# A change to a kernel

A Trainium2 kernel in Tile. Each change is traced through the code before it is run; then its result is given, and at the end why.

## The inputs

From the reference program:

~~~python
D_MODEL = 1024
BATCH = 1
SEQ = 1024
DEPTH = 2
GRID_W = 64
CTX_LEN = 256
N_HEADS = 4
HEAD_DIM = 64
V_DIM = 2 * HEAD_DIM
QK_WIDTH = N_HEADS * 2 * HEAD_DIM
ATTN_WIDTH = N_HEADS * V_DIM
SSM_WIDTH = D_MODEL // 4
SSM_P = 16
SSM_G = SSM_WIDTH // SSM_P
SSM_N = 64
FNET_WIDTH = D_MODEL // 4
FNET_G = 4
FNET_C = FNET_WIDTH // FNET_G
MIX_WIDTH = ATTN_WIDTH + SSM_WIDTH + FNET_WIDTH
IN_WIDTH = 2 * QK_WIDTH + ATTN_WIDTH + SSM_WIDTH + FNET_WIDTH
D_FF = 4 * D_MODEL
Q_BLOCK = 128
ROPE_BASE = 10000.0
EPS = 1e-6
kernel_name = 'hybrid_diffattn_s5_fnet_dit_block'
~~~

The reference program's inputs, by name, type and shape:

~~~text
x: float32 [1, 1024, 1024]
c: float32 [1, 1024]
ctx: float32 [1, 256, 1024]
c_ctx: float32 [1024]
w_mod: float32 [2, 1024, 6144]
b_mod: float32 [2, 6144]
g_norm1: float32 [2, 1024]
w_in: float32 [2, 1024, 2048]
g_qnorm: float32 [2, 64]
g_knorm: float32 [2, 64]
lam_q1: float32 [2, 64]
lam_k1: float32 [2, 64]
lam_q2: float32 [2, 64]
lam_k2: float32 [2, 64]
g_subln: float32 [2, 128]
ssm_a_re: float32 [2, 2, 16, 64]
ssm_a_im: float32 [2, 2, 16, 64]
ssm_log_dt: float32 [2, 2, 16]
ssm_b_re: float32 [2, 2, 16, 64, 16]
ssm_b_im: float32 [2, 2, 16, 64, 16]
ssm_c_re: float32 [2, 2, 16, 16, 64]
ssm_c_im: float32 [2, 2, 16, 16, 64]
ssm_d: float32 [2, 256]
w_glu: float32 [2, 256, 256]
b_glu: float32 [2, 256]
w_fnet: float32 [2, 4, 64, 64]
w_out: float32 [2, 1024, 1024]
g_norm2: float32 [2, 1024]
w_ff1: float32 [2, 1024, 4096]
w_ff2: float32 [2, 4096, 1024]
~~~

## The kernel

This version passes the check below. Parts that the changes do not touch are left out, as marked.

~~~python
import math
from itertools import chain
from contextlib import ExitStack, contextmanager, nullcontext
import numpy as np
import concourse.bacc as bacc
import concourse.bass as bass
import concourse.tile as tile
from concourse import mybir
from concourse.bass_utils import run_bass_kernel_spmd
from concourse.masks import make_identity
F32 = mybir.dt.float32
F32R = mybir.dt.float32r
BF16 = mybir.dt.bfloat16
I32 = mybir.dt.int32
AF = mybir.ActivationFunctionType
ALU = mybir.AluOpType
AX = mybir.AxisListType
DEPTH = 2
D = 1024
SEQ = 1024
CTX = 256
TOK = SEQ + CTX
NH = 4
DH = 64
SG = 16
SN = 64
SP = 16
NCH = TOK // 8
FF = 4096
EPS = 1e-6
KD = D // 128
GROUPS = ((0, 512), (512, 512), (1024, 256))
_INS = ('x', 'c', 'ctx', 'c_ctx', 'w_mod', 'b_mod', 'g_norm1', 'w_in', 'g_qnorm', 'g_knorm',
# ... lines 34 to 39 left out
    row = (t // 64).astype(np.float32)[..., None]
# ... lines 41 to 58 left out
class Block:
    def __init__(self, ctx, tc, io, out):
        self.tc, self.nc, self.io, self.out = tc, tc.nc, io, out
        self.pools = {}
        self.n = 0
        self.smtag = 'sm'
        ctx.enter_context(self.scope(cst=1, psm=1, s5=16, kv=4, w4=8, r2=3, t2=4))
        self.pools['pd'] = ctx.enter_context(tc.tile_pool(name='pd', bufs=1, space=bass.MemoryType.DRAM))
    @contextmanager
    def scope(self, psum=None, **bufs):
        old = dict(self.pools)
        with ExitStack() as ctx:
            for n, b in bufs.items():
                self.pools[n] = ctx.enter_context(self.tc.tile_pool(name=self.nm(n + '_'), bufs=b, reuse_waits='tile'))
            for n, b in (psum or {}).items():
                self.pools[n] = ctx.enter_context(self.tc.tile_pool(
                    name=self.nm(n + '_'), bufs=b, space=bass.MemoryType.PSUM, reuse_waits='tile'))
            yield
        self.pools = old
    def dense(self, f, **bufs):
        return self.scope(psum={'b': 8 - f, 'f': f}, **bufs)
    def nm(self, s):
        self.n += 1
        return f'{s}{self.n}'
    def tl(self, pool, shape, dt=F32):
        return self.pools[pool].tile(list(shape), dt, tag=pool, name=self.nm(pool + '_t'))
    def s5(self, shape, dt=F32):
        return self.tl('s5', shape, dt)
    def w4(self, shape, dt=F32):
        return self.tl('w4', shape, dt)
    def r2(self, shape=(128, 512), dt=F32):
        return self.tl('r2', shape, dt)
    def t2(self, shape=(128, 512), dt=F32):
        return self.tl('t2', shape, dt)
    def bg(self, shape, dt=F32):
        return self.tl('bg', shape, dt)
    def pb(self, shape=(128, 512)):
        return self.tl('b', shape)
    def pf(self, shape=(128, 512)):
        return self.tl('f' if 'f' in self.pools else 'b', shape)
    def psmall(self, shape, tag, bufs, dt=F32):
        return self.pools['psm'].tile(list(shape), dt, tag=tag, name=self.nm(tag), bufs=bufs)
    def sm(self, cols, dt=F32):
        return self.psmall([128, 32], self.smtag, 5, dt)[:, 0:cols]
    def c1(self, shape, name, dt=F32):
        return self.pools['cst'].tile(list(shape), dt, tag=name, name=self.nm(name))
    def dram(self, shape, name):
        return self.pools['pd'].tile(list(shape), F32, tag=name, name=name)
    def rsqrt(self, x, y, n):
        self.nc.gpsimd.tensor_tensor(y, x, self.mhalf[:, 0:n], ALU.pow)
    def exp_exact(self, out, x, n):
        v = self.nc.vector
        k, r, p = (self.sm(n) for _ in range(3))
        e = self.sm(n, I32)
        v.tensor_scalar(r, x, -87.0, 88.7, ALU.max, ALU.min)
        v.tensor_scalar(k, r, 1.4426950408889634, 12582912.0, ALU.mult, ALU.add)
        v.tensor_scalar(k, k, -12582912.0, None, ALU.add)
# ... lines 116 to 122 left out
    def cmul(self, eng, o, a, b, t):
        eng.tensor_tensor(t[0], a[0], b[0], ALU.mult)
        eng.tensor_tensor(t[1], a[1], b[1], ALU.mult)
        eng.tensor_tensor(t[2], a[0], b[1], ALU.mult)
        eng.tensor_tensor(t[3], a[1], b[0], ALU.mult)
        eng.tensor_tensor(o[0], t[0], t[1], ALU.subtract)
        eng.tensor_tensor(o[1], t[2], t[3], ALU.add)
    def split(self, raw, h, l, eng=None):
        self.nc.scalar.copy(h, raw)
        (eng or self.nc.vector).tensor_tensor(l, raw, h, ALU.subtract)
    def load_raw(self):
        nc, io = self.nc, self.io
        dma = nc.sync.dma_start
        scr = self.bg((128, 11, 32))
        ab = self.bg((32, 2, 128))
        rows = self.bg((128, 128))
        bm = self.bg((96, 128))
        small = []
# ... lines 141 to 143 left out
        for l in range(2):
            for d in range(2):
                small.append((scr[d * 64:d * 64 + 64, 2, l * 16:l * 16 + 16], io['ssm_log_dt'][l, d:d + 1].to_broadcast([64, 16])))
        small.append((rows[0:8], io['c'].rearrange('o (k p) -> (o k) p', p=128)))
        small.append((rows[8:16], io['c_ctx'].rearrange('(k p) -> k p', p=128)))
        o = 16
        for n, m in (('g_norm1', 16), ('g_norm2', 16), ('b_glu', 4)):
            small.append((rows[o:o + m], io[n].rearrange('l (k p) -> (l k) p', p=128)))
            o += m
        small.append((rows[52:54], io['g_subln']))
        small.append((bm, io['b_mod'].rearrange('l (k p) -> (l k) p', p=128)))
        xv = io['x'].rearrange('o (c i) d -> (o c) i d', i=8)
        cv = io['ctx'].rearrange('o (c i) d -> (o c) i d', i=8)
        raw = []
        for t in range(10):
# ... lines 159 to 165 left out
            for a, b in small[t * 2:t * 2 + 2]:
                dma(a, b)
        return raw, rows, bm, scr, ab
    def setup(self, rows, bm):
        nc, io = self.nc, self.io
        self.idn = self.c1([128, 128], 'idn')
# ... lines 172 to 176 left out
        th = self.bg((16, 128))
        nc.scalar.activation(th, rows[0:16], AF.Tanh, scale=0.5)
        nc.vector.scalar_tensor_tensor(rows[0:16], th, 1.0, rows[0:16], ALU.add, ALU.mult)
        p = self.pb((128, 54))
        nc.tensor.transpose(p, rows[0:54], self.idn[0:54, 0:54])
        self.vc = self.c1([128, 54], 'vc')
        nc.vector.tensor_copy(self.vc, p)
# ... lines 184 to 195 left out
        self.am = [[self.c1([128, KD, 2], f'am{l}{j}') for j in range(2)] for l in range(DEPTH)]
        self.XD = self.dram([KD, 128, TOK], 'XD')
        self.MD = self.dram([KD, 128, TOK], 'MD')
        self.QD = self.dram([10, 2, 128, 512], 'QD')
        self.KD = self.dram([NH, 2, 128, TOK], 'KD')
        self.UF = self.dram([TOK, 512], 'UF')
        self.HD = self.dram([SG, SP, 8, NCH], 'HD')
        self.PD = [self.dram([8, 128, 2, 4, 128], f'PD{l}') for l in range(DEPTH)]
# ... lines 204 to 208 left out
    def lambdas(self):
# ... lines 210 to 215 left out
        for j in range(2):
            nc.vector.tensor_tensor(pr[:, j], lam[:, 2 * j], lam[:, 2 * j + 1], ALU.mult)
        s = self.sm(4)
        nc.vector.reduce_sum(s.rearrange('p (j l) -> p j l', j=2), pr, axis=AX.X)
        e = self.sm(4)
        self.exp_exact(e, s, 4)
        self.nlam = self.c1([128, 2], 'nlam')
# ... lines 223 to 227 left out
    def xtiles(self):
        t = [self.tl('kv', [128, 2, TOK]) for _ in range(4)]
        return [t[k // 2][:, k % 2] for k in range(KD)]
    def load_x(self, raws):
        nc, io = self.nc, self.io
        X = self.xtiles()
        ssq = self.c1([128, 10], 'ssq0')
        rb = []
        for g, (s, w) in enumerate(GROUPS):
            nt = w // 128
            raw = raws[g * 4:g * 4 + nt]
            for t, r in enumerate(raw):
                jk = self.tl('qk', [128, D], BF16)
                nc.scalar.activation(jk, r, AF.Square, accum_out=ssq[:, g * 4 + t:g * 4 + t + 1])
            for k in range(KD):
                p = self.pb()
# ... lines 244 to 247 left out
                else:
                    nc.scalar.copy(X[k][:, s:s + w], p[:, :w])
        ms, rs = self.sm(10), self.sm(10)
        nc.vector.tensor_scalar(ms, ssq, 1.0 / D, EPS, ALU.mult, ALU.add)
        self.rsqrt(ms, rs, 10)
# ... lines 253 to 255 left out
    def mod_apply(self, l, j0, nb, pv):
# ... lines 257 to 262 left out
        for m, gn in ((1, self.gn1), (4, self.gn2)):
            lo, hi = max(j0, m * 8), min(j0 + nb, m * 8 + 8)
            if lo < hi:
                nc.vector.scalar_tensor_tensor(self.am[l][m // 4][:, lo - m * 8:hi - m * 8], self.mod[l][:, lo:hi, :], 1.0,
                                               gn[:, l, lo - m * 8:hi - m * 8].unsqueeze(2).to_broadcast([128, hi - lo, 2]),
                                               ALU.add, ALU.mult)
    def mod_first(self, l):
# ... lines 270 to 277 left out
        for b in range(2):
            ps = [self.pf((4, 512)) for _ in range(2)]
            for k in range(KD):
# ... lines 281 to 287 left out
                nc.scalar.copy(w[0], raw)
                (nc.gpsimd if k % 3 == 1 and b * KD + k < 13 else nc.vector).tensor_tensor(w[1], raw, w[0], ALU.subtract)
                for j in range(2):
                    for e in range(2):
                        nc.tensor.matmul(ps[j], cs[:, k], w[e][:, j * 512:j * 512 + 512],
                                         start=(k == 0 and e == 0), stop=(k == KD - 1 and e == 1))
            pt = self.pb((128, 8, 4))
            for j in range(2):
# ... lines 296 to 299 left out
            self.mod_apply(l, b * 8, 8, pt)
    def mod_rest(self, l, blocks, wt, at, dve, n=512, gate=False):
        nc, io = self.nc, self.io
        nb = n // 128
        def reduce(b, acc):
            if gate:
                r = self.sm(8).rearrange('p (i v) -> p i v', v=2)
                for v in range(2):
                    p = self.pf((128, 4, 128))
                    for i in range(nb):
                        nc.tensor.transpose(p[:, i], acc[v][:, i * 128:i * 128 + 128], self.idn)
                    nc.vector.reduce_sum(r[:, :, v], p, axis=AX.X)
                self.mod_apply(l, b * nb, nb, r)
                return
            p = self.pf((128, nb, 2))
            for i in range(nb):
                for v in range(2):
                    nc.tensor.matmul(p[:, i, v:v + 1], acc[v][:, i * 128:i * 128 + 128], self.ones[:, 0:1],
                                     start=(i + v == 0), stop=(i + v == nb), skip_group_check=True)
            self.mod_apply(l, b * nb, nb, p)
        prev = None
        for b in blocks:
            if n < 512 and prev is not None:
                reduce(*prev)
                prev = None
            acc = [at([128, n]) for _ in range(2)]
            for k in range(KD):
                w = wt([128, n])[:, 0:n]
                with self.tc.issue_after(self.fetched.ins) if gate else nullcontext():
                    nc.sync.dma_start(w, io['w_mod'][l, k * 128:(k + 1) * 128, b * n:(b + 1) * n])
                for v in range(2):
# ... lines 331 to 341 left out
                if k % 2 == 1:
                    yield
                if prev is not None and k == 3:
                    reduce(*prev)
                    prev = None
# ... lines 347 to 353 left out
        def load(i):
            b, hf = bursts[i]
            ws = []
            for q in range(4):
                w = self.tl('t2' if i % 2 else ('r2', 'r2', 'r2', 'mw')[q], [128, 512])
                nc.sync.dma_start(w, io['w_mod'][l, (hf * 4 + q) * 128:(hf * 4 + q + 1) * 128, b * 512:b * 512 + 512])
                ws.append(w)
            return ws
# ... lines 362 to 381 left out
    def norm_rb(self, rs, w):
        nc = self.nc
        dg = self.t2()
        for t in range(w // 128):
            nc.vector.tensor_scalar(dg[:, t * 128:(t + 1) * 128], self.idn, rs[:, t:t + 1], None, ALU.mult)
        rb = self.pb()
        nc.tensor.matmul(rb[:, :w], self.ones, dg[:, :w], start=True, stop=True)
        return rb
    def norm_stats(self, X, s, w):
# ... lines 391 to 405 left out
        for t in range(nt):
            nc.tensor.matmul(ps[:, t:t + 1], acc[0][:, t * 128:(t + 1) * 128], self.ones[:, 0:1],
                             start=(t == 0), stop=(t == nt - 1), skip_group_check=True)
        ms, rs = self.sm(nt), self.sm(nt)
        nc.vector.tensor_scalar(ms, ps, 1.0 / D, EPS, ALU.mult, ALU.add)
        self.rsqrt(ms, rs, nt)
        yield
        yield self.norm_rb(rs, w)
    def norm(self, X, H, L, s, w, A, B):
        for rb in self.norm_stats(X, s, w):
            yield
        self.norm_apply(X, H, L, s, w, rb[:, :w], A, B)
        yield
    def norm_apply(self, X, H, L, s, w, rb, A, B):
        nc = self.nc
        v = 0 if s < SEQ else 1
        for k in range(KD):
            t = self.t2()
            nc.vector.scalar_tensor_tensor(t[:, :w], X[k][:, s:s + w], A[:, k, v:v + 1], rb, ALU.mult, ALU.mult)
            nc.scalar.activation(H[k][:, s:s + w], t[:, :w], AF.Identity, bias=B[:, k, v:v + 1])
            if k in (1, 4):
                nc.scalar.activation(t[:, :w], t[:, :w], AF.Identity, bias=B[:, k, v:v + 1])
                nc.gpsimd.tensor_tensor(L[k][:, s:s + w], t[:, :w], H[k][:, s:s + w], ALU.subtract)
            else:
                nc.vector.scalar_tensor_tensor(L[k][:, s:s + w], t[:, :w], B[:, k, v:v + 1], H[k][:, s:s + w],
                                               ALU.add, ALU.subtract)
    def norm1(self, X, rb):
        with self.tc.high_priority():
            self.mod_first(0)
        H, L = self.pairs()
        for s, w in ((0, 256), (256, 256), (512, 512), (1024, 256)):
            o = s % 512
            self.norm_apply(X, H, L, s, w, rb[s // 512][:, o:o + w], self.am[0][0], self.mod[0][:, 0:8, :])
        return H, L
    def pairs(self):
        t = [self.s5([128, TOK], F32R) for _ in range(2 * KD)]
        return t[0:4] + t[8:12], t[4:8] + t[12:16]
    def spill(self, X):
        for k in range(KD):
            self.nc.sync.dma_start(self.XD[k], X[k])
    def rope_tables(self, l):
# ... lines 447 to 451 left out
        for j, n in enumerate(('g_qnorm', 'g_knorm')):
# ... lines 453 to 464 left out
            self.rope.append(tb)
    def qk_post(self, p, j, t, dst):
        nc = self.nc
        v = nc.vector
# ... lines 469 to 471 left out
        nc.scalar.activation(sq, p, AF.Square)
        ss, rs = self.sm(8), self.sm(8)
        v.reduce_sum(ss, sq, axis=AX.X)
        v.tensor_scalar(ss, ss, 1.0 / DH, EPS, ALU.mult, ALU.add)
        self.rsqrt(ss, rs, 8)
        if t < 8:
            tc, ts = (self.rope[j][:, h, t].unsqueeze(1).to_broadcast([128, 8, 64]) for h in range(2))
            v.tensor_tensor(dst, n, tc, ALU.mult)
            halves = [x.rearrange('p h (s d) -> p h s d', s=2) for x in (sq, n, ts)]
            v.tensor_tensor(halves[0], halves[1][:, :, ::-1], halves[2], ALU.mult)
            v.tensor_tensor(dst, dst, sq, ALU.add)
        else:
            v.tensor_tensor(dst, n, self.gq[j].unsqueeze(1).to_broadcast([128, 8, 64]), ALU.mult)
        v.tensor_tensor(dst, dst, rs.unsqueeze(2).to_broadcast([128, 8, 64]), ALU.mult)
    def stack(self, dst, x):
        nc = self.nc
        p = self.pb((128, 4, 128))
        for h in range(NH):
            nc.tensor.transpose(p[:, h], x[:, 2 * h:2 * h + 2].rearrange('p m d -> p (m d)'), self.idn)
        st = [self.t2((128, 4, 128), F32R) for _ in range(2)]
        self.split(p, *st)
        for e in range(2):
            nc.sync.dma_start(dst[e], st[e].bitcast(F32))
    def in_weights(self, l, j, ks=range(KD), eng=None):
        W = []
        for k in ks:
            r = self.r2()
            self.fetched = self.nc.sync.dma_start(r, self.io['w_in'][l, k * 128:(k + 1) * 128, j * 512:(j + 1) * 512])
            w = self.w4([128, 2, 512], F32R)
            self.split(r, w[:, 0], w[:, 1], eng)
            W.append(w)
        return W
    def in_proj(self, l, H, L, V, W0, pre):
        nc, io = self.nc, self.io
        last = l == DEPTH - 1
        late = []
        for j in (3, 1, 0):
            W = W0 if j == 3 else self.in_weights(l, j)
            for t in range(10):
                if last and t >= 8 and j == 0:
                    continue
                if j == 3 and t and pre is not None:
                    next(pre, None)
                cols = 256 if (last and t >= 8 and j == 3) else 512
                ts = slice(t * 128, (t + 1) * 128)
                p = self.pb()
                n = 0
                for k in range(KD):
                    for a, b in ((H[k], 0), (L[k], 0), (H[k], 1)):
                        nc.tensor.matmul(p[:, :cols], a[:, ts], W[k][:, b, :cols], start=(n == 0), stop=(n == 23))
                        n += 1
                if j < 2:
                    q = self.tl('qk', (128, 8, 64))
                    self.qk_post(p.rearrange('p (h d) -> p h d', h=8), j, t, q)
                    late.append(([self.KD[:, e, :, ts].rearrange('h p c -> p h c') if j else
                                  self.QD[t, e].rearrange('p (h c) -> p h c', h=NH) for e in range(2)], q))
                else:
                    f = self.t2()
                    nc.scalar.copy(f[:, :cols], p[:, :cols])
                    if t < 8:
                        nc.sync.dma_start(self.UF[0:SEQ].rearrange('(p i) c -> i p c', i=8)[7 - t], f)
                    else:
                        for i4 in range(4):
                            r = SEQ + (15 - t - (t - 8) * 3 - i4) * 32
                            nc.sync.dma_start(self.UF[r:r + 32, 0:cols], f[i4 * 32:i4 * 32 + 32, :cols])
                if len(late) > 2:
                    self.stack(*late.pop(0))
                yield
        W = self.in_weights(l, 2)
        for half in range(2):
            for t in range(10):
                ts = slice(t * 128, (t + 1) * 128)
                p = self.pb()
                n = 0
                for k in range(4 * half, 4 * half + 4):
                    for a, b in ((H[k], 0), (L[k], 0), (H[k], 1)):
                        nc.tensor.matmul(p, a[:, ts], W[k][:, b], start=(n == 0), stop=(n == 11))
                        n += 1
                if half == 0:
                    if t % 5 == 0:
                        V.append(self.tl('kv', [128, 5, 512]))
                    nc.scalar.copy(V[t // 5][:, t % 5], p)
                else:
                    v = V[t // 5][:, t % 5]
                    nc.vector.tensor_tensor(v, v, p, ALU.add)
                if t % 2 and late:
                    self.stack(*late.pop(0))
                if t % 2:
                    yield
    def attention(self, l, V):
        nc = self.nc
        ST = []
        def load_k(h):
            ST.append([self.s5([128, TOK], F32R) for _ in range(2)])
            for m in range(2):
                for e in range(2):
                    nc.sync.dma_start(ST[h][m][e * 64:e * 64 + 64].bitcast(F32), self.KD[h, e, m * 64:m * 64 + 64])
        def load_q(t, pool='qs'):
            QS = [self.tl(pool, [128, 2, 4, 128], F32R) for _ in range(2)]
            for e in range(2):
                src = self.QD[t, e].rearrange('(m d) c -> d m c', m=2)
                for r in range(2):
                    dst = QS[e][r * 64:r * 64 + 64].rearrange('p m h c -> p m (h c)')
                    nc.sync.dma_start(dst.bitcast(F32), src)
            return QS
        def scores(h, t, QS, n):
            full = t < 8
            def product(dst, m, a, b):
                for e in range(2):
                    nc.tensor.matmul(dst, QS[e][:, m, h], ST[h][m][:, a:b], start=(e == 0), stop=(e == 1))
            C = self.pb((128, 2, CTX))
            for m in range(2):
                product(C[:, m], m, SEQ, TOK)
            mx = self.psmall([128, 2, 2], 'mx', 4)
            sm = self.psmall([128, 2, 2], 'es', 5)
            nc.vector.tensor_reduce(mx[:, :, 0], C, AX.X, ALU.max, negate=True)
            PR = [E[m][n % 4] for m in range(2)]
            for m in range(2):
                if full:
                    S = self.tl('s', [128, SEQ])
                    for a in (0, 512):
                        product(S[:, a:a + 512], m, a, a + 512)
                    nc.vector.tensor_reduce(mx[:, m, 1:2], S, AX.X, ALU.max, negate=True)
                    nc.vector.tensor_tensor(mx[:, m, 0:1], mx[:, m, 0:1], mx[:, m, 1:2], ALU.min)
                    nc.scalar.activation(PR[m][:, 0:SEQ], S, AF.Exp, bias=mx[:, m, 0:1], accum_out=sm[:, m, 1:2])
                nc.scalar.activation(PR[m][:, SEQ:TOK], C[:, m], AF.Exp, bias=mx[:, m, 0:1], accum_out=sm[:, m, 0:1])
            if full:
                nc.vector.tensor_tensor(sm[:, :, 0], sm[:, :, 0], sm[:, :, 1], ALU.add)
            return PR, sm
        def combine(h, t, PR, sm):
            k0 = 0 if t < 8 else SEQ
            r = self.psmall([128, 2], 'rr', 4)
            nc.vector.reciprocal(r, sm[:, :, 0])
            nc.vector.scalar_tensor_tensor(r[:, 1:2], sm[:, 0, 0:1], r[:, 1:2], self.nlam[:, l:l + 1], ALU.mult, ALU.mult)
            k1 = TOK - (512 if l else 0)
            nc.vector.scalar_tensor_tensor(PR[0][:, k0:k1], PR[1][:, k0:k1], r[:, 1:2], PR[0][:, k0:k1], ALU.mult, ALU.add)
            if k1 < TOK:
                nc.gpsimd.tensor_scalar(PR[1][:, k1:], PR[1][:, k1:], r[:, 1:2], None, ALU.mult)
                nc.gpsimd.tensor_tensor(PR[0][:, k1:], PR[0][:, k1:], PR[1][:, k1:], ALU.add)
            return PR[0], r[:, 0:1]
        def values(h, t, PR, r0, AX4, ssq, n):
            WT = WTS[n % 2]
            full = t < 8
            po = self.pb((128, 384))
            o = po[:, 256:384]
            for s, w in ((SEQ, CTX), (0, 512), (512, 512))[:3 if full else 1]:
                p = po[:, 0:256] if s == SEQ else self.pb()
                for c in range(0, w, 128):
                    nc.tensor.transpose(p[:, c:c + 128], PR[:, s + c:s + c + 128], self.idn)
                nc.scalar.copy(WT[:, s:s + w], p[:, :w])
            ks = (8, 9, 0, 1, 2, 3, 4, 5, 6, 7)[:10 if full else 2]
            for c, kt in enumerate(ks):
                nc.tensor.matmul(o, WT[:, kt * 128:(kt + 1) * 128], V[kt // 5][:, kt % 5, h * 128:(h + 1) * 128],
                                 start=(c == 0), stop=(c == len(ks) - 1))
            nc.vector.tensor_scalar(AX4[:, h], o, r0, None, ALU.mult)
            jk = self.tl('jk', [128, 128])
            nc.scalar.activation(jk, AX4[:, h], AF.Square, accum_out=ssq[:, h:h + 1])
            if h == NH - 1:
                ms, rs = self.sm(4), self.sm(4)
                nc.vector.tensor_scalar(ms, ssq, 1.0 / 128, EPS, ALU.mult, ALU.add)
                self.rsqrt(ms, rs, 4)
                nc.gpsimd.tensor_tensor(AX4, AX4, rs.unsqueeze(2).to_broadcast([128, NH, 128]), ALU.mult)
        def finish(t, AX4, pool='ot'):
            p = self.pb((128, 4, 128))
            for a in range(NH):
                nc.tensor.transpose(p[:, a], AX4[:, a], self.idn)
            OT = self.tl(pool, [128, 4, 128])
            nc.scalar.activation(OT, p, AF.Copy, scale=self.gsub[:, l:l + 1])
            nc.sync.dma_start(self.MD[0:NH, :, t * 128:(t + 1) * 128].rearrange('h p c -> p h c'), OT)
        pend, done = [], []
        load_k(0)
        order = range(8) if l == DEPTH - 1 else (0, 1, 2, 8, 3, 4, 9, 5, 6, 7)
        nxt = load_q(0, 'w4')
        for h in range(1, NH):
            load_k(h)
        E = [[self.s5([128, TOK]) for _ in range(4)] for _ in range(2)]
        ww = self.tl('kv', [128, 2, TOK])
        WTS = [ww[:, i] for i in range(2)]
        for i, t in enumerate(order):
            QS = nxt
            if i + 1 < len(order):
                nxt = load_q(order[i + 1])
            AX4 = self.tl('ax' if i + 1 < len(order) else 't2', [128, 4, 128])
            ssq = self.psmall([128, 4], 'ssq', 3)
            for h in range(NH):
                old = pend.pop(0) if len(pend) > 2 else None
                if old is not None:
                    w = combine(*old[:4])
                pend.append((h, t, *scores(h, t, QS, i * NH + h), AX4, ssq, i * NH + h))
                if old is not None:
                    values(*old[:2], *w, *old[4:])
                if h == 2 and len(done) > 1:
                    finish(*done.pop(0))
                yield
            done.append((t, AX4))
        for old in pend:
            values(*old[:2], *combine(*old[:4]), *old[4:])
        for a in done[:-1]:
            finish(*a)
        self.rest = lambda: finish(*done[-1], 't2')
    def ssm_setup(self, scr, raw):
        nc, io = self.nc, self.io
        v = nc.vector
        N = 32
# ... lines 676 to 694 left out
        for j, (q, o) in enumerate(((0.25, math.pi / 2), (0.0, 0.0))):
# ... lines 696 to 701 left out
            v.scalar_tensor_tensor(r, k, -1.2556659145962e-06, r, ALU.mult, ALU.add)
            v.tensor_scalar(r, r, o, 3.1415925, ALU.add, ALU.min)
            v.tensor_scalar(r, r, -3.1415925, None, ALU.max)
            nc.scalar.activation(cs[:, j], r, AF.Sin)
        e = nc.vector
        PW = self.bg([128, 9, 2, N])
# ... lines 708 to 712 left out
        for a in (1, 2, 4):
            tm = [pw[:, i, 0:a] for i in range(4)]
            src = PW[:, 1:1 + a]
            mul = [PW[:, a, j].unsqueeze(1).to_broadcast([128, a, N]) for j in range(2)]
            dst = PW[:, 1 + a:1 + 2 * a]
            self.cmul(e, (dst[:, :, 0], dst[:, :, 1]), (src[:, :, 0], src[:, :, 1]), mul, tm)
        den, nr, t0, t1 = (scr[:, 7 + i] for i in range(4))
        ab = (PW[:, 1, 0], PW[:, 1, 1])
# ... lines 721 to 735 left out
        for l in range(2):
            ls = slice(l * 16, l * 16 + 16)
            PT = self.bg([128, 2, 8, 2, SG])
            for a in range(2):
# ... lines 740 to 742 left out
        WT = self.tl('pt', [128, 26, 2, N])
# ... lines 744 to 748 left out
        for i, o, n, k in ((0, 2, 2, 1), (0, 4, 4, 2), (0, 8, 4, 3), (4, 12, 4, 3), (16, 18, 2, 5), (16, 20, 4, 6), (16, 24, 2, 7)):
            tm = [pw[:, j, 0:n] for j in range(4)]
            mul = [cs[:, j, k + 1].unsqueeze(1).to_broadcast([128, n, N]) for j in range(2)]
            src, dst = WT[:, i:i + n], WT[:, o:o + n]
            self.cmul(e, (dst[:, :, 0], dst[:, :, 1]), (src[:, :, 0], src[:, :, 1]), mul, tm)
        for l in range(2):
            for b in (0, 4):
                WS = self.tl('pu', [128, 4, 52, 2])
                nc.scalar.copy(WS, WT[:, :, :, l * 16 + b * 2:l * 16 + b * 2 + 8].rearrange('p k j (b g) -> p b (k j) g', g=2))
                nc.sync.dma_start(self.WD[l][b:b + 4].rearrange('b p k j g -> p b (k j g)'), WS.rearrange('p b k g -> p b (k g)'))
    def ssm_weights(self, l, dma):
        nc, io = self.nc, self.io
        v = nc.vector
        if l == 0:
# ... lines 763 to 767 left out
            v.tensor_copy(self.Dd, p)
        ls = slice(l * 16, l * 16 + 16)
        bb = self.bg((128, 2, SG, SP))
        for j, n in enumerate(('ssm_b_re', 'ssm_b_im')):
# ... lines 772 to 774 left out
        BB = self.bg([128, 2, SG, SP])
# ... lines 776 to 778 left out
        CC = self.bg([128, 2, SG, SP])
# ... lines 780 to 787 left out
    def ssm_params(self, l, eng, eng2):
        nc = self.nc
        PT = self.tl('pt', [128, 2, 8, 2, SG])
        nc.sync.dma_start(PT, self.TD[l])
        lo, hi = slice(0, 64), slice(64, 128)
        for b in range(8):
            g0 = b * 2
            gs = slice(g0, g0 + 2)
            sh = [128, 2, 8, SP]
            BW = self.tl('bw', [128, 264])
            BC = BW[:, 0:160].rearrange('p (e g q) -> p e g q', e=5, g=2)
            WT = BW[:, 160:264].rearrange('p (k j g) -> p j g k', k=26, j=2)
# ... lines 800 to 806 left out
            BV = self.bg([128, 2, 2, 128])
            R = self.bg([128, 2, 2, 128])
            oo = ([BV[:, j] for j in range(2)], [R[:, :, j] for j in range(2)])
            for h, (a, c, dst) in enumerate(((pv, bb, oo[0]), (pr, cc, oo[1]))):
                o = [d.rearrange('p g (i q) -> p g i q', q=SP) for d in dst]
                for i, op in enumerate((ALU.subtract, ALU.add)):
                    en = nc.vector if l == 0 and h == 1 and b % 2 == 0 else eng
                    en.tensor_tensor(tm[0], a[0], c[i], ALU.mult)
                    en.tensor_tensor(tm[1], a[1], c[1 - i], ALU.mult)
                    en.tensor_tensor(o[i], tm[0], tm[1], op)
            (nc.vector if l == 0 and b % 2 == 0 else eng).tensor_scalar(R[:, :, 1], R[:, :, 1], -1.0, None, ALU.mult)
            eng.tensor_scalar(BC[:, 4], BC[:, 3], -1.0, None, ALU.mult)
            VT = self.tl('bh' if 'bh' in self.pools else 'bg', [128, 2, 2, 128])
# ... lines 820 to 824 left out
            KF = self.tl('bh' if 'bh' in self.pools else 'bg', [16, 2, 15 * SP])
# ... lines 826 to 843 left out
            TB = self.tl('bh' if 'bh' in self.pools else 'bg', [128, 2, 2, NCH])
# ... lines 845 to 858 left out
    def ssm(self, l):
        nc, io = self.nc, self.io
        last = l == DEPTH - 1
        c0 = 32 if last else 0
        work = self.tl('kv', [128, 2, 8, NCH])
        HH = work[:, 0]
        ut = self.tl('kv', [128, 2560])
        U = ut[:, 0:2048].rearrange('c (j f) -> c j f', j=8)
        for h in range(2):
            nc.sync.dma_start(U[:, :, h * 128:h * 128 + 128],
                              self.UF[0:SEQ, h * 128:h * 128 + 128].rearrange('(c j) f -> c j f', j=8))
        def x1(i, part=128):
            return work[0:part, 1, 2 * i:2 * i + 2]
        def states(b):
            g0 = b * 2
            PA = self.tl('pa', [128, 2, 5, 128])
# ... lines 875 to 880 left out
            CS = self.bg([128, 2, 2, NCH])
            nc.sync.dma_start(CS, self.CD[l][b])
            uc = ut[0:32, 2304:2560].rearrange('c (j f) -> c j f', j=8)
            nc.sync.dma_start(uc, self.UF[SEQ:TOK, g0 * 16:g0 * 16 + 32].rearrange('(j c) f -> c j f', c=32))
            UC = x1(2, 32)[:, :, 0:128]
            UM = ut[:, 2048:2304].rearrange('c (g f) -> c g f', g=2)
            for dst, src in ((UC, uc), (UM, U[:, :, g0 * 16:g0 * 16 + 32])):
                for g in range(2):
                    nc.scalar.copy(dst[:, g].rearrange('c (j q) -> c j q', j=8), src[:, :, g * 16:g * 16 + 16])
            p = self.pf((128, 2, NCH))
            for g in range(2):
                nc.tensor.transpose(p[:, g, 0:32], UC[:, g], self.idn[0:32, 0:32])
                nc.tensor.transpose(p[:, g, 32:160], UM[:, g], self.idn)
            UT = x1(b % 2)
            nc.scalar.copy(UT, p)
            VS = self.bg([128, 2, 2, NCH])
            for g in range(2):
                p = self.pf((128, 2, NCH))
                for j in range(2):
                    nc.tensor.matmul(p[:, j], PA[:, g, 1 + j], UT[:, g], start=True, stop=True)
                nc.scalar.copy(VS[0:64, :, g], p[0:64])
                nc.scalar.copy(VS[64:128, :, g, 0:32], p[64:128, :, 0:32][:, :, ::-1])
# ... lines 903 to 916 left out
            S = VS
            nc.vector.memset(S[0:64, :, :, 0:1], 0.0)
            nc.vector.memset(S[64:128, :, :, 31:32], 0.0)
            for j, op in enumerate((ALU.subtract, ALU.add)):
                a, c = T1[:, j], T2[:, 1 - j]
                nc.vector.tensor_tensor(S[0:64, j, :, 1:160], a[0:64, :, 0:159], c[0:64, :, 0:159], op)
                if not last:
                    nc.vector.tensor_tensor(S[64:128, j, :, 0:31], a[64:128, :, 0:31][:, :, ::-1],
                                            c[64:128, :, 0:31][:, :, ::-1], op)
# ... lines 926 to 928 left out
        def readout(b, PA, UT, S):
            g0 = b * 2
            y = self.pf((128, 2, NCH))
            for g in range(2):
                nc.tensor.matmul(y[:, g, c0:], PA[:, g, 0], UT[:, g, c0:], start=True, stop=False)
                nc.tensor.matmul(y[:, g, c0:], PA[:, g, 3], S[:, 0, g, c0:], start=False, stop=False)
                nc.tensor.matmul(y[:, g, c0:], PA[:, g, 4], S[:, 1, g, c0:], start=False, stop=True)
            yv = y[:, :, c0:]
            sq, y4 = (x1(2 + i)[:, :, c0:] for i in range(2))
# ... lines 938 to 948 left out
        for b in range(9):
            cur = (b, states(b)) if b < 8 else None
            yield
            if prev is not None:
                readout(prev[0], *prev[1])
                yield
            prev = cur
    def glu(self, l):
        nc, io = self.nc, self.io
        last = l == DEPTH - 1
        c0 = 32 if last else 0
        hh = self.tl('kv', [128, 2, 8, NCH])
        hT = [hh[:, b] for b in range(2)]
# ... lines 962 to 965 left out
        for o in range(2):
            for (s, w) in GROUPS[:2 if last else 3]:
                hv = [hT[k][:, s // 128:s // 128 + 4, 32:160] if s < SEQ else hT[k][:, :, 0:32] for k in range(2)]
                sh = (128, 4, 128) if s < SEQ else (128, 8, 32)
                z = self.pb(sh)
                for k in range(2):
                    nc.tensor.matmul(z, wg[:, k, o * 128:o * 128 + 128], hv[k], start=(k == 0), stop=(k == 1))
                th = self.w4(sh)
                nc.scalar.activation(th, z, AF.Tanh, bias=self.bgl[:, l, o:o + 1])
                nc.vector.scalar_tensor_tensor(th, th, 1.0, hv[o], ALU.add, ALU.mult)
                nc.sync.dma_start(self.MD[4 + o][:, s:s + w], th.rearrange('p a b -> p (a b)'))
            yield
    def fnet(self, l):
        nc, io = self.nc, self.io
        last = l == DEPTH - 1
        wb = self.bg((128, 2, 128))
        nc.vector.memset(wb, 0.0)
# ... lines 983 to 988 left out
        for hf in range(2):
            for s in range(2):
                nc.tensor.matmul(p[:, hf, s], d64[:, s], wb[:, hf], start=True, stop=True)
        BD = self.tl('fb', [128, 2, 256])
        nc.vector.tensor_copy(BD.rearrange('p h c -> p (h c)'), p.rearrange('p h s c -> p (h s c)'))
        MM = self.tl('kv', [128, 2, TOK])
        M = [MM[:, b] for b in range(2)]
        v = nc.vector
        fx = self.UF[0:SEQ, 256:512].rearrange('(h q p) c -> q p h c', h=2, q=4)
        ps = [[self.pf() for _ in range(2)] for _ in range(2)]
        yield
# ... lines 1000 to 1011 left out
        for hf in range(2):
            X = [self.bg([128, 512]) for _ in range(2)]
            for e in range(2):
                nc.scalar.copy(X[e], ps[hf][e])
            P, Q = self.pf((128, 2, 256)), self.pf((128, 2, 256))
            for e in range(2):
                nc.tensor.matmul(P[:, e], BD[:, hf, 0:128], X[e][:, 0:256], start=True, stop=True)
            for e in range(2):
                nc.tensor.matmul(Q[:, e], BD[:, hf, 128:256], X[e][:, 256:512], start=True, stop=True)
            nc.tensor.matmul(Q[:, 0, 0:1], BD[:, hf, 0:128], X[0][:, 256:257], start=True, stop=True, skip_group_check=True)
            pc = self.bg([128, 2, 256])
            nc.scalar.copy(pc, P)
            dst = M[hf][:, 0:SEQ].rearrange('c (i e p) -> c e p i', i=4, e=2)
            pv, qv = (a.rearrange('c e (p i) -> c e p i', i=4) for a in (pc, Q))
            for e in range(2):
                v.tensor_tensor(dst[:, e, 0:64], pv[:, e], qv[:, e], ALU.add)
            v.tensor_tensor(dst[:, 1, 64:128], pv[:, 1, ::-1, ::-1], qv[:, 1, ::-1, ::-1], ALU.subtract)
            v.tensor_tensor(dst[:, 0, 64:128, 1:4], pv[:, 0, ::-1, 3:0:-1], qv[:, 0, ::-1, 3:0:-1], ALU.subtract)
            v.tensor_tensor(dst[:, 0, 65:128, 0], pv[:, 0, 63:0:-1, 0], qv[:, 0, 63:0:-1, 0], ALU.subtract)
            nc.scalar.copy(M[hf][:, 0:1], pc[:, 0, 0:1])
            nc.scalar.copy(M[hf][:, 64:65], Q[:, 0, 0:1])
            yield
        if not last:
            tc_ = self.tl('ft', [128, 2, 512])
            nc.sync.dma_start(tc_, io['k_dftc'])
            f = self.bg([128, 2, 256])
            nc.sync.dma_start(f, self.UF[SEQ:TOK, 256:512].rearrange('(e p) c -> p e c', e=2))
            for hf in range(2):
                p = self.pf()
                for e in range(2):
                    nc.tensor.matmul(p, f[:, e, hf * 128:hf * 128 + 128], tc_[:, e], start=(e == 0), stop=(e == 1))
                X = self.bg([128, 512])
                nc.scalar.copy(X, p)
                p = self.pf((128, 256))
                for e in range(2):
                    nc.tensor.matmul(p, BD[:, hf, e * 128:e * 128 + 128], X[:, e * 256:e * 256 + 256],
                                     start=(e == 0), stop=(e == 1))
                nc.scalar.copy(M[hf][:, SEQ:TOK], p)
            yield
        n = SEQ if last else TOK
        for hf in range(2):
            nc.sync.dma_start(self.MD[6 + hf][:, 0:n], M[hf][:, 0:n])
    def out_proj(self, l, fill):
        nc, io = self.nc, self.io
        groups = GROUPS if l < DEPTH - 1 else ((0, 512), (512, 256), (768, 256))
        X = self.xtiles()
        H, L = self.pairs()
        wo = io['w_out'][l].rearrange('(k p) c -> p k c', p=128)
        def mix(g):
            s, w = groups[g]
            for k in range(KD):
                r = self.r2()
                nc.sync.dma_start(r[:, :w], self.MD[k][:, s:s + w])
                self.split(r[:, :w], H[k][:, s:s + w], L[k][:, s:s + w])
        def weights(c):
            W = [self.tl('w4' if c < 4 else 'wo', [128, KD, 128], F32R) for _ in range(2)]
            for a in range(2):
                r = self.r2((128, 4, 128))
                nc.sync.dma_start(r, wo[:, a * 4:a * 4 + 4, c * 128:(c + 1) * 128])
                self.split(r, W[0][:, a * 4:a * 4 + 4], W[1][:, a * 4:a * 4 + 4])
            return W
        W = {0: weights(0)}
        mix(0)
        norms = []
        for g, (s, w) in enumerate(groups):
            v = 0 if s < SEQ else 1
            norms.append(self.norm(X, H, L, s, w, self.am[l][1], self.mod[l][:, 24:32, :]))
            for c in range(KD):
                if g == 0 and c + 1 < KD:
                    W[c + 1] = weights(c + 1)
                if g < 2 and c == 5:
                    mix(g + 1)
                xs = X[c][:, s:s + w]
# ... lines 1085 to 1091 left out
                nc.vector.scalar_tensor_tensor(xs, p[:, :w], self.mod[l][:, 16 + c, v:v + 1], xs, ALU.mult, ALU.add)
                if g == 0 and c == 1:
                    self.rest()
                if g or c > 4:
                    self.step(fill)
                next(norms[g])
                if g and c in ((1, 2, 3), (2, 4, 5))[g - 1]:
                    next(norms[g - 1])
        return X, H, L, norms[-1]
    def ffn(self, l, X, H, L, pre, fill, tail):
# ... lines 1102 to 1104 left out
        w2 = io['w_ff2'][l]
        n = TOK if ng == 3 else SEQ
        def up(f):
            W = [self.w4([128, KD, 128], F32R) for _ in range(2)]
            for a in range(2):
                r = self.r2((128, 4, 128))
                self.fetched = nc.sync.dma_start(r, w1[:, a * 4:a * 4 + 4, f * 128:(f + 1) * 128])
                self.split(r, W[0][:, a * 4:a * 4 + 4], W[1][:, a * 4:a * 4 + 4])
            return W
        def first(W, hid, g):
            s, w = GROUPS[g]
            p = self.pb()
            q = 0
            for k in range(KD):
                for a, b in ((0, H), (0, L), (1, H)):
                    nc.tensor.matmul(p[:, :w], W[a][:, k], b[k][:, s:s + w], start=(q == 0), stop=(q == 23))
                    q += 1
            t = self.t2()
            nc.scalar.activation(t[:, :w], p[:, :w], AF.Relu)
            nc.vector.tensor_tensor(t[:, :w], p[:, :w], t[:, :w], ALU.mult)
            self.split(t[:, :w], hid[0][:, s:s + w], hid[1][:, s:s + w])
        def down(f):
            W = [self.w4([128, D], F32R) for _ in range(2)]
            for a in range(2):
                r = self.r2()
                nc.sync.dma_start(r, w2[f * 128:(f + 1) * 128, a * 512:(a + 1) * 512])
                self.split(r, W[0][:, a * 512:(a + 1) * 512], W[1][:, a * 512:(a + 1) * 512])
            return W
        def second(parts, c, g):
            s, w = GROUPS[g]
            cs = slice(c * 128, (c + 1) * 128)
            p = self.pb()
            n = 3 * len(parts)
            for q in range(n):
                hid, W = parts[q // 3]
                a, b = ((0, 0), (0, 1), (1, 0))[q % 3]
                nc.tensor.matmul(p[:, :w], W[a][:, cs], hid[b][:, s:s + w], start=(q == 0), stop=(q == n - 1))
            xs = X[c][:, s:s + w]
            nc.vector.scalar_tensor_tensor(xs, p[:, :w], self.mod[l][:, 40 + c, g // 2:g // 2 + 1], xs, ALU.mult, ALU.add)
        last = FF // 128 - 2
        W1 = [up(0), up(1)]
        for f in range(0, last + 1, 2):
            hid = [[self.tl('hid', [128, n], F32R) for _ in range(2)] for _ in range(2)]
            W2 = []
# ... lines 1149 to 1151 left out
            for q, (i, g) in enumerate(order):
# ... lines 1153 to 1157 left out
                first(W1[i], hid[i], g)
            if f == last:
                for _ in fill:
                    pass
            parts = list(zip(hid, W2))
            for g in range(ng):
                for c in range(KD):
                    if early < ng and g == 0 and c == 1 + l:
                        for _ in pre:
                            pass
                    if early < ng and g == 1 and c == 0:
                        for i in range(2):
                            first(W1[i], hid[i], early)
                    if f < last and g == max(ng - 2, ng - early) and c in (0, 4):
                        if c == 0:
                            W1 = []
                        W1.append(up(f + 2 + c // 4))
                    second(parts, c, g)
                    if f == last:
                        next(tail)
                    elif f and (c == 7 or (c == 3 and g < 2)):
                        self.step(fill)
        next(tail, None)
# ... lines 1181 to 1184 left out
        for _ in range(8):
# ... lines 1186 to 1200 left out
    def store_part(self, X, o, i, a, copy):
        p = self.pb()
        for k in range(4):
            self.nc.tensor.transpose(p[:, k * 128:(k + 1) * 128], X[a * 4 + k][:, i * 128:(i + 1) * 128], self.idn)
        copy(o[:, a * 512:(a + 1) * 512], p)
# ... lines 1206 to 1227 left out
    def step(self, gen, n=1):
        old, self.smtag = self.smtag, 'smf'
        for _ in range(n):
            next(gen, None)
        self.smtag = old
    def mixers(self, l):
        if l == 0:
            with self.scope(pt=1, bh=2, bw=2):
                yield from self.ssm_params(0, self.nc.gpsimd, self.nc.vector)
        with self.scope(fb=1, ft=2):
            yield from self.fnet(l)
        with self.scope(pa=2):
            yield from self.ssm(l)
    def early(self, l):
        with self.scope(bg=3, ac=4):
            yield from self.mod_rest(l, range(12), self.bg, lambda z: self.tl('ac', z), lambda b, v: True, gate=True)
        with self.scope(bg=4, bw=1, pt=1):
            self.ssm_weights(l, self.nc.sync)
            yield
            yield from self.ssm_params(l, self.nc.gpsimd, self.nc.gpsimd)
    def run(self):
        W0 = [None] * DEPTH
        tail = None
        for l in range(DEPTH):
            with self.dense(4, bg=7, qk=3, rope=1, rt=2):
                fill = self.mixers(l)
                if l == 0:
                    raw, rows, bm, scr, ab = self.load_raw()
                    self.setup(rows, bm)
                    self.smtag = 'smf'
                    with self.scope(pt=1, pu=2):
                        self.ssm_setup(scr, ab)
                    self.smtag = 'sm'
                    X, rb = self.load_x(raw)
                    H, L = self.norm1(X, rb)
                    with self.tc.issue_after(self.fetched.ins):
                        W0[0] = self.in_weights(0, 3, range(KD), self.nc.gpsimd)
                    with self.tc.issue_after(self.fetched.ins):
                        self.spill(X)
                    self.smtag = 'smf'
                    self.ssm_weights(0, self.nc.sync)
                    self.lambdas()
                    self.smtag = 'sm'
                V = []
                self.rope_tables(l)
# ... lines 1273 to 1293 left out
def kernel(**inputs):
# ... lines 1295 to 1298 left out
    io = {n: nc.dram_tensor(f'in_{n}_dram', list(a.shape), F32, kind='ExternalInput').ap() for n, a in arrays.items()}
    shape = list(arrays['x'].shape)
    out = nc.dram_tensor('out_0_dram', shape, F32, kind='ExternalOutput').ap()
    with tile.TileContext(nc, schedule_with_timeline_sim=True) as tc, ExitStack() as ctx:
        Block(ctx, tc, io, out).run()
    if not nc.is_finalized():
        nc.finalize()
    res = run_bass_kernel_spmd(nc, [{f'in_{n}_dram': a for n, a in arrays.items()}], core_ids=[0])
    return res.results[0]['out_0_dram']
~~~

## The check

Each version is built for the chip and then run in the instruction-level simulator with its race detector on. The run must end, and the outputs must be finite and agree with the reference within bounds. A version can fail by a data race, a semaphore race, a deadlock, NaN or inf, wrong values, a read of memory that it has not written, or a refusal by the build. The simulator fills memory that was never written with NaN and refuses most reads of bytes that still belong to an earlier tile. Tile gives a tile its slot at its first write; tiles of one tag take their slots in the order in which the code first writes them, while other ready work may be reordered; a deadlock over slots is found when the kernel is built.

## Change 1, to the kernel above

~~~diff
--- before.py
+++ after.py
@@ -563,37 +563,48 @@
         ST = []
         def load_k(h):
             ST.append([self.s5([128, TOK], F32R) for _ in range(2)])
-            for m in range(2):
-                for e in range(2):
-                    nc.sync.dma_start(ST[h][m][e * 64:e * 64 + 64].bitcast(F32), self.KD[h, e, m * 64:m * 64 + 64])
+            for e in range(2):
+                nc.sync.dma_start(ST[h][e].bitcast(F32), self.KD[h, e])
         def load_q(t, pool='qs'):
-            QS = [self.tl(pool, [128, 2, 4, 128], F32R) for _ in range(2)]
+            QS = [self.tl(pool, [128, 4, 128], F32R) for _ in range(2)]
             for e in range(2):
-                src = self.QD[t, e].rearrange('(m d) c -> d m c', m=2)
-                for r in range(2):
-                    dst = QS[e][r * 64:r * 64 + 64].rearrange('p m h c -> p m (h c)')
-                    nc.sync.dma_start(dst.bitcast(F32), src)
+                nc.sync.dma_start(QS[e].bitcast(F32), self.QD[t, e].rearrange('p (h c) -> p h c', h=NH))
             return QS
         def scores(h, t, QS, n):
             full = t < 8
-            def product(dst, m, a, b):
-                for e in range(2):
-                    nc.tensor.matmul(dst, QS[e][:, m, h], ST[h][m][:, a:b], start=(e == 0), stop=(e == 1))
             C = self.pb((128, 2, CTX))
-            for m in range(2):
-                product(C[:, m], m, SEQ, TOK)
+            S = [self.tl('s', [128, SEQ]) for _ in range(2)] if full else None
             mx = self.psmall([128, 2, 2], 'mx', 4)
             sm = self.psmall([128, 2, 2], 'es', 5)
-            nc.vector.tensor_reduce(mx[:, :, 0], C, AX.X, ALU.max, negate=True)
             PR = [E[m][n % 4] for m in range(2)]
-            for m in range(2):
-                if full:
-                    S = self.tl('s', [128, SEQ])
-                    for a in (0, 512):
-                        product(S[:, a:a + 512], m, a, a + 512)
-                    nc.vector.tensor_reduce(mx[:, m, 1:2], S, AX.X, ALU.max, negate=True)
-                    nc.vector.tensor_tensor(mx[:, m, 0:1], mx[:, m, 0:1], mx[:, m, 1:2], ALU.min)
-                    nc.scalar.activation(PR[m][:, 0:SEQ], S, AF.Exp, bias=mx[:, m, 0:1], accum_out=sm[:, m, 1:2])
+            def product(m, a, q):
+                e, f = ((0, 0), (1, 0), (0, 1))[q]
+                r = slice(m * 64, m * 64 + 64)
+                b = min(a + 512, SEQ) if a < SEQ else TOK
+                dst = S[m][:, a:b] if a < SEQ else C[:, m]
+                return nc.tensor.matmul(dst, QS[e][r, h], ST[h][f][r, a:b], start=(q == 0), stop=(q == 2))
+            rows = [[(0, SEQ, q) for q in range(3)], []]
+            if full:
+                rows[0] += [(0, a, q) for a in (0, 512) for q in range(3)]
+                rows[1] += [(1, a, q) for a in (0, 512) for q in range(3)]
+            rows[1] += [(1, SEQ, q) for q in range(3)]
+            at = [0, 0]
+            while rows[0] or rows[1]:
+                m = 0 if rows[0] and (not full or not rows[1] or at[0] <= at[1]) else 1
+                x = rows[m].pop(0)
+                at[m] += 288 if x[1] == SEQ else 544
+                product(*x)
+                if x == (0, SEQ, 2):
+                    nc.vector.tensor_reduce(mx[:, 0, 0:1], C[:, 0], AX.X, ALU.max, negate=True)
+            if full:
+                nc.vector.tensor_reduce(mx[:, 1, 1:2], S[1], AX.X, ALU.max, negate=True)
+            nc.vector.tensor_reduce(mx[:, 1, 0:1], C[:, 1], AX.X, ALU.max, negate=True)
+            for m in ((1, 0) if full else ()):
+                if m == 0:
+                    nc.vector.tensor_reduce(mx[:, m, 1:2], S[m], AX.X, ALU.max, negate=True)
+                nc.vector.tensor_tensor(mx[:, m, 0:1], mx[:, m, 0:1], mx[:, m, 1:2], ALU.min)
+                nc.scalar.activation(PR[m][:, 0:SEQ], S[m], AF.Exp, bias=mx[:, m, 0:1], accum_out=sm[:, m, 1:2])
+            for m in (1, 0):
                 nc.scalar.activation(PR[m][:, SEQ:TOK], C[:, m], AF.Exp, bias=mx[:, m, 0:1], accum_out=sm[:, m, 0:1])
             if full:
                 nc.vector.tensor_tensor(sm[:, :, 0], sm[:, :, 0], sm[:, :, 1], ALU.add)
~~~

### Trace

1. The hunk, in the diff's order.
- `load_k`: `ST[h][e]` (tag `s5`, [128, TOK], F32R) is now one whole copy of `KD[h, e]`. The second index changes from map m to part e (high or low).
- `load_q`: `QS[e]` shrinks from [128, 2, 4, 128] to [128, 4, 128], one DMA from `QD[t, e]`, tags `w4` and `qs`.
- `scores`, head: `C` stays one `pb` tile (128, 2, 256) fp32. Two `S` tiles of tag `s` ([128, 1024]) are now named together. `PR` moves up.
- `product`: three matmuls with K = 64 on partitions `m * 64` to `m * 64 + 64`, in place of two with K = 128.
- `rows`/`at`: the matmuls of m = 0 and m = 1 are interleaved.
- The max-reduces over `C` are split per m. The `min` and `Exp` run in the order m = 1, 0.

2. Do the new loads match what `stack` writes? It transposes `x[:, 2 * h:2 * h + 2]` as `(m d)`, so `p[:, h]` has partition m·64 + d and 128 tokens in the free dimension. `st[e]` goes to `KD[:, e, :, ts]` and `QD[t, e]`. So `ST[h][e][r]` is part e of K for map m, and `QS[e][r, h]` is part e of Q for map m. All ten `ts` slices of `KD` are written under j = 1. On the last layer `QD[8]` and `QD[9]` are skipped, and `order = range(8)` never loads them. Both DMA sides are F32 through `bitcast(F32)`, so there is no cast on the sync queue.

3. Is the arithmetic kept? The old `ST[h][m]` held Kh on partitions 0-63 and Kl on 64-127, with `QS[e]` duplicated on both halves. That gave (Qh + Ql)·(Kh + Kl). The new `((0, 0), (1, 0), (0, 1))[q]` gives Qh·Kh + Ql·Kh + Qh·Kl. Only Ql·Kl is dropped, a product of two residuals that is small beside the rest.

4. Are the operands legal? For m = 1, lhsT `QS[e][64:128, h]` is [64, 128] and rhs `ST[h][f][64:128, a:b]` is [64, 512] or [64, 256]. Both start at partition 64. The Trainium skill, "TensorE: Matmul & The Clock Gate", states that the row tile position is where both operands start, at 0, 32, 64 or 96. So m = 0 is row tile 0 and m = 1 is row tile 64. The outputs are 128 partitions from 0, at most 512 fp32 columns, one bank each.

5. Banks. `C` is 2 × 256 × 4 = 2048 bytes, one bank. `C[:, 0]` is bytes 0-1023 and `C[:, 1]` is bytes 1024-2047. Each `S[m]` is 4096 bytes, two banks, split at a = 512. `S[0]` and `S[1]` are both live and sit in different banks. `C` is the only bank that both row tiles write.

6. The interleave for a full tile (t = 0), with C0 = `C[:, 0]`, A = columns 0:512, B = 512:1024, and `at` after each matmul:
1 C0q0 (288, 0); 2 S1Aq0 (288, 544); 3 C0q1 (576, 544); 4 S1Aq1 (576, 1088); 5 C0q2 (864, 1088), then the reduce of C0; 6 S0Aq0 (1408, 1088); 7 S1Aq2 (1408, 1632); 8 S0Aq1 (1952, 1632); 9 S1Bq0 (1952, 2176); 10 S0Aq2 (2496, 2176); 11 S1Bq1 (2496, 2720); 12 S0Bq0 (3040, 2720); 13 S1Bq2 (3040, 3264); 14 S0Bq1 (3584, 3264); 15 C1q0 (3584, 3552); 16 C1q1 (3584, 3840); 17 S0Bq2; 18 C1q2.
All 18 matmuls are issued, 9 per row tile. For t = 8 and 9, `not full` drains `rows[0]` first: C0q0-q2, the reduce, then C1q0-q2.

7. Do open groups clear each other's written-bits? The Trainium skill, "PSUM — Partial Sum Buffer", states that a starting matmul clears the bits of its whole bank, but not the data. C0 closes at 5 and C1 starts at 15, so no group is open in that bank then. C0's data stays readable for the later `Exp`. The four S groups each own a bank, so S0B being open across 15 and 16 is harmless. Every group opens with `start=(q == 0)`.

8. Can row tiles 0 and 64 write the bank of `C` together? The same PSUM page warns that this collides, and that software must synchronise it. Queue order alone does not separate them, because different row tiles overlap in time. In the non-full case the two groups are adjacent on TensorE. The reduce `tensor_reduce(mx[:, 0, 0:1], C[:, 0], ...)` is traced straight after C0q2 and before C1q0 in both cases. It reads C0, so it waits for C0q2 to complete. C1q0 writes the same bank of the same tile from another engine, and Tile serialises a same-bank pair of two engines within one tile. So C1q0 waits for the reduce. The chain C0q2 → reduce → C1q0 keeps the two row tiles apart. C0q0 and C0q1 finish before C0q2, since matmuls complete in program order.

9. Slot reuse across row tiles. When `C` takes a bank that an earlier tile held, the release depends on all accessors of that tile. An earlier `C` is last read by the ScalarE `Exp`, which follows all its matmuls. For `S`, `S[1]` is first written at 2 and `S[0]` at 6, so the physical slot may swap row tiles between calls. Each reuse waits on the release after the previous `Exp` read. The K = 128 transposes in `values` write other `pb` tiles.

10. Slots of tag `s`. The scope that sets the `s` and `qs` buffers is in the left-out part of `run`. As traced, the printed code has two `S` live. With two slots, the next call's 2 waits on `Exp` of an earlier `S`, and that `Exp` depends only on its own call's matmuls and reduces. No cycle forms. With one slot, 6 would wait for `S[1]`'s readers. The printed lines do not fix the count, so this stays open as a risk. SBUF use does not grow: `s5` still holds 8 `ST` plus 8 `E`, and `QS` halves to 2 KiB per partition.

11. Writers before readers of `mx` and `sm`. Full case: `mx[:, 0, 0:1]` is written after 5, then `mx[:, 1, 1:2]` and `mx[:, 1, 0:1]`. The m = 1 `min` reads both. `mx[:, 0, 1:2]` is written under `if m == 0` before its `min`. The `Exp` over `C[:, m]` is traced after both `min`s and uses the merged bias. All four `sm` columns are written before the final add. Non-full case: only `mx[:, m, 0:1]` and `sm[:, m, 0:1]` are used, both written, and `combine` reads `sm[:, :, 0]` and `PR` from `k0 = SEQ`. VectorE and ScalarE reads of `C` are in one tile and one bank, so Tile orders them.

12. Weighing. The layout, the accumulation flags and the statistics are consistent, and the dropped term is small. The riskiest new access is C1q0, row tile 64 writing the bank that row tile 0 just wrote. It is closed by `if x == (0, SEQ, 2): nc.vector.tensor_reduce(mx[:, 0, 0:1], C[:, 0], ...)`, which sits between the two groups. The remaining risks are that pair being reported as a bank conflict, then a slot deadlock on `s`. Neither follows from the printed lines, so the version is expected to pass.

Verdict before the run: it passes the check (chance of passing: 66 in 100).

### Result

The version passed the check.

## Why change 1 passed

A near version failed with a data race:

~~~text
PsumBankConflict: PSUM bank conflict (core 0): PE WRITE(b_t774_3908) and the earlier PE WRITE(b_t774_3908) both use PSUM bank 4, partitions 0-31, and nothing orders them: the earlier instruction is PE instruction #1477 and engine PE is only synchronized with PE instructions through #1426. PSUM collision: two Tensor Engine matmuls from different row tiles (stationary operands at SBUF partitions 0 and 64, tiling mode 64x128) write the same PSUM bank quadrant (partitions 0-127 and 0-127) without ordering. The PE array runs different row tiles of one tiling mode concurrently; on trn2 this is NRT error 1004 (PSUM_COLLISION) at 4 or more fp32 columns per matmul and silently wrong sums at 1-2 colum [cut]
~~~

From that version to this one:

~~~diff
--- before.py
+++ after.py
@@ -589,23 +589,20 @@
                 rows[1] += [(1, a, q) for a in (0, 512) for q in range(3)]
             rows[1] += [(1, SEQ, q) for q in range(3)]
-            at, last = [0, 0], None
+            at = [0, 0]
             while rows[0] or rows[1]:
                 m = 0 if rows[0] and (not full or not rows[1] or at[0] <= at[1]) else 1
                 x = rows[m].pop(0)
                 at[m] += 288 if x[1] == SEQ else 544
-                ins = product(*x)
+                product(*x)
                 if x == (0, SEQ, 2):
-                    last = ins
-                if x == (1, SEQ, 0):
-                    self.tc.add_manual_dep(ins.ins, last.ins.name, mybir.DependencyInfo(
-                        mybir.DependencyClass.Sync, mybir.DependencyReason.DATA), reason='bank')
+                    nc.vector.tensor_reduce(mx[:, 0, 0:1], C[:, 0], AX.X, ALU.max, negate=True)
+            if full:
+                nc.vector.tensor_reduce(mx[:, 1, 1:2], S[1], AX.X, ALU.max, negate=True)
+            nc.vector.tensor_reduce(mx[:, 1, 0:1], C[:, 1], AX.X, ALU.max, negate=True)
             for m in ((1, 0) if full else ()):
-                nc.vector.tensor_reduce(mx[:, m, 1:2], S[m], AX.X, ALU.max, negate=True)
-                if m:
-                    nc.vector.tensor_reduce(mx[:, :, 0], C, AX.X, ALU.max, negate=True)
+                if m == 0:
+                    nc.vector.tensor_reduce(mx[:, m, 1:2], S[m], AX.X, ALU.max, negate=True)
                 nc.vector.tensor_tensor(mx[:, m, 0:1], mx[:, m, 0:1], mx[:, m, 1:2], ALU.min)
                 nc.scalar.activation(PR[m][:, 0:SEQ], S[m], AF.Exp, bias=mx[:, m, 0:1], accum_out=sm[:, m, 1:2])
-            if not full:
-                nc.vector.tensor_reduce(mx[:, :, 0], C, AX.X, ALU.max, negate=True)
             for m in (1, 0):
                 nc.scalar.activation(PR[m][:, SEQ:TOK], C[:, m], AF.Exp, bias=mx[:, m, 0:1], accum_out=sm[:, m, 0:1])
~~~

The weakest place is `C = self.pb((128, 2, CTX))`: 2 × 256 × 4 = 2048 bytes, one PSUM bank. After the change it is written by K = 64 matmuls from partitions 0 (m = 0) and 64 (m = 1). The deciding rule is in the Trainium skill, "PSUM — Partial Sum Buffer", and the message repeats it: different row tiles must not write one bank at the same time, and software has to order them.

The line that holds it is `nc.vector.tensor_reduce(mx[:, 0, 0:1], C[:, 0], AX.X, ALU.max, negate=True)` under `if x == (0, SEQ, 2)`. It waits for the last m = 0 write to `C`. The first m = 1 write touches the same bank of the same tile from another engine, so Tile makes it wait for the reduce.

The near version read `C` only after both groups, with `mx[:, :, 0], C`, and used `add_manual_dep` instead. Its message shows two PE writes to `b_t774_3908`, bank 4, from partitions 0 and 64, unordered. In the printed code, `C` is the only tile of tag `b` that K = 64 matmuls write from both partitions 0 and 64 (the `S` tiles have tag `s`), so these are the `C[:, 0]` and `C[:, 1]` groups. Why the manual edge gave no order is not shown. The old kernel used K = 128 from partition 0, one row tile, so queue order sufficed. Behaviour on the chip: not run.

The trace in hindsight. The forecast was right. Step 8 decided it: the chain from the last `C[:, 0]` matmul through the reduce to the first `C[:, 1]` matmul is exactly what the near version lacked. One clause of step 10 is false: the `Exp` over `S` does not depend only on its own call, since it overwrites `E[m][n % 4]` and so also waits for `combine` and `values` of call n - 4. Those are traced earlier, so the conclusion that no cycle forms stands. The 18-matmul interleave of step 6 recounts as written, ending at (4128, 4128). Step 10 rested on the left-out part of `run` for the buffer count of tag `s`; the pass shows no slot deadlock. Step 9 rested on Tile's release waits, not on a printed line; the run reported no conflict there. Step 3 called the dropped Ql·Kl term small without a number; the outputs agreed within bounds.

To carry over. When a change splits matmuls into row tiles (operands starting at partition 0 and 64), list every PSUM bank that both tiles write. For each, find the instruction traced between the two groups that waits for the first and holds back the second.
